# A change to a kernel

A Trainium2 kernel in Tile for eight cores. Each change is traced through the code before it is run; then its result is given, and at the end why.

## The inputs

From the reference program:

~~~python
D_MODEL = 1024
BATCH = 1
SEQ = 512
DEPTH = 1
RWKV_HEAD_DIM = 64
RWKV_HEADS = D_MODEL // (2 * RWKV_HEAD_DIM)
RWKV_WIDTH = RWKV_HEADS * RWKV_HEAD_DIM
DECAY_LORA = 64
ICLR_LORA = 64
GATE_LORA = 128
GN_EPS = 64e-5
N_DIR = 2
DA_HEAD_DIM = 64
DA_HEADS = D_MODEL // (4 * DA_HEAD_DIM)
DA_V_DIM = 2 * DA_HEAD_DIM
DA_QK_WIDTH = DA_HEADS * 2 * DA_HEAD_DIM
DA_V_WIDTH = DA_HEADS * DA_V_DIM
SUBLN_EPS = 1e-5
Q_BLOCK = 128
ROPE_THETA = 500000.0
ROPE_DIM = DA_HEAD_DIM // 4
D_FF = 4 * D_MODEL
PLE_DIM = 256
N_BRANCH = 2
RMS_EPS = 1e-6
RWKV_COLS = 3 * RWKV_WIDTH + N_DIR * DECAY_LORA + N_DIR * ICLR_LORA + GATE_LORA
DA_COLS = 2 * DA_QK_WIDTH + DA_V_WIDTH
GATE_COLS = N_BRANCH * D_MODEL
IN_COLS = RWKV_COLS + DA_COLS + GATE_COLS
kernel_name = "hybrid_rwkv7_diffattn_gated_encoder"
~~~

The reference program's inputs, by name, type and shape, before any split over the cores:

~~~text
x: bfloat16 [1, 512, 1024]
p: bfloat16 [1, 1, 512, 256]
norm_mix: bfloat16 [1, 1024]
w_in: bfloat16 [1, 1024, 5504]
shift_mu_prev: bfloat16 [1, 1920]
shift_mu_next: bfloat16 [1, 1920]
rwkv_w0: bfloat16 [1, 2, 512]
rwkv_w2: bfloat16 [1, 2, 64, 512]
rwkv_a0: bfloat16 [1, 2, 512]
rwkv_a2: bfloat16 [1, 2, 64, 512]
rwkv_g2: bfloat16 [1, 128, 512]
rwkv_k_k: bfloat16 [1, 512]
rwkv_k_a: bfloat16 [1, 512]
rwkv_r_k: bfloat16 [1, 8, 64]
rwkv_ln_w: bfloat16 [1, 512]
rwkv_ln_b: bfloat16 [1, 512]
rwkv_w_o: bfloat16 [1, 512, 1024]
da_lq1: bfloat16 [1, 64]
da_lk1: bfloat16 [1, 64]
da_lq2: bfloat16 [1, 64]
da_lk2: bfloat16 [1, 64]
da_subln_w: bfloat16 [1, 128]
da_w_o: bfloat16 [1, 512, 1024]
w_out: bfloat16 [1, 1024, 1024]
norm_ffn: bfloat16 [1, 1024]
w_ff1: bfloat16 [1, 1024, 4096]
w_ff2: bfloat16 [1, 4096, 1024]
norm_ple: bfloat16 [1, 1024]
w_ple_gate: bfloat16 [1, 1024, 1024]
w_ple_proj: bfloat16 [1, 256, 1024]
norm_final: bfloat16 [1024]
~~~

## The kernel

This version passes the check below. Parts that the changes do not touch are left out, as marked.

~~~python
import math
import numpy as np
import ml_dtypes
from concourse import mybir
import concourse.bass as bass
ALU = mybir.AluOpType
AF = mybir.ActivationFunctionType
BF = mybir.dt.bfloat16
F32 = mybir.dt.float32
ALL = ("core_a", "core_b", "hbm")
G8 = [list(range(8))]
def input_shard_spec():
    return {
        "x": (None, ALL, None),
        "p": (None, None, ALL, None),
        "rwkv_w0": (None, None, ALL),
        "rwkv_w2": (None, None, None, ALL),
        "rwkv_a0": (None, None, ALL),
        "rwkv_a2": (None, None, None, ALL),
        "rwkv_g2": (None, None, ALL),
        "rwkv_k_k": (None, ALL),
        "rwkv_k_a": (None, ALL),
# ... lines 23 to 28 left out
def _consts():
# ... lines 30 to 34 left out
    S, T = s[:, None], t[None, :]
    D = d[:, None]
    strict = np.where(D == 0, S < T, S > T).astype(np.float32)
    incl = np.where(D == 0, S <= T, S >= T).astype(np.float32)
    m4 = np.concatenate([strict, incl, strict, incl], axis=1)
    lv, lvt = [], []
    for l in (1, 2, 4, 8, 16, 32):
        same = (S // (2 * l)) == (T // (2 * l))
        lo = same & ((S // l) % 2 == 1) & ((T // l) % 2 == 0)
        hi = same & ((S // l) % 2 == 0) & ((T // l) % 2 == 1)
# ... lines 45 to 76 left out
def kernel(tc, ins, outs):
    nc = tc.nc
    PE, V, A, P, SP = nc.tensor, nc.vector, nc.scalar, nc.gpsimd, nc.sync
# ... lines 80 to 83 left out
    scanm_d = nc.inline_tensor(scanm_np)
    CE = math.exp(-0.5)
    with tc.sbuf_pool(name="sb", bufs=1) as sb, tc.psum_pool(name="ps", bufs=1) as pp:
        GROUPS = {
            "s0": ("loA", "hA"), "s1": ("hT", "f2_0"), "s2": ("w_gtb", "w_ff"), "s6": ("w_rw", "w_pg"), "s7": ("w_out", "fin"),
            "b0": ("thw", "lnv", "x1"), "b1": ("lw", "x2"), "b2": ("I_", "x3"), "b4": ("junk", "oo"),
            "d0": ("twd", "x1g"), "d1": ("tha", "n1_sq"), "d2": ("na", "x2g"), "d3": ("kf", "n2_sq"), "d4": ("sqk", "sq3"),
            "d5": ("dgk", "x3g"), "d6": ("kT", "mg"), "d7": ("warm", "mb"), "d8": ("prk", "dq"), "d10": ("e3", "yo"),
            "d11": ("sgd", "rv"), "f0": ("AM", "f1"), "f1": ("PTs", "fR0"), "t1": ("t1", "lno"), "t2": ("t2", "oR"),
            "zu": ("xn", "ZU"), "g0": ("ZR", "f2_1"), "g1": ("ZV", "f2_2"),
        }
        TAGS = {n: g for g, ns in GROUPS.items() for n in ns}
        ROT = {"Xr": 4, "Tmr": 4, "Umr": 4, "pe": 2, "u": 2, "dm": 2}
        def T(name, shape, dt=BF, rot=None):
            if rot:
                return sb.tile(shape, dt, name=name, tag=rot, bufs=ROT[rot])
            return sb.tile(shape, dt, name=name, tag=TAGS.get(name, name))
        def PS(tag, shape=(128, 512), dt=F32):
            return pp.tile(list(shape), dt, name="ps_" + tag, tag=tag, bufs={"r": 5, "o": 3}[tag])
        def nosync(after, before):
            tc.add_manual_dep(after.ins, before.ins.name,
                              mybir.DependencyInfo(mybir.DependencyClass.NoSync, mybir.DependencyReason.DATA), reason="order")
        tanhs = []
        def ld(dst, src, eng=SP):
            return eng.dma_start(out=dst, in_=src)
        def after(later, first):
            tc.add_manual_dep(later.ins, first.ins.name,
                              mybir.DependencyInfo(mybir.DependencyClass.Sync, mybir.DependencyReason.DATA), reason="queue")
            return later
        ET = mybir.EngineType
        with tc.manual_schedule(engines={ET.PE, ET.DVE, ET.Activation, ET.SP}):
            warm = T("warm", [128, 512])
            V.memset(warm[:], 0.0)
            psw = PS("o")
            for i in range(9):
                PE.matmul(psw[:], warm[:, 0:128], warm[:], start=True, stop=True)
            cst = T("cst", [128, big.shape[1]])
            pa = T("pa", [15, 128])
# ... lines 122 to 152 left out
            C = {k: cst[:, o:o + n] for k, (o, n) in offs.items()}
# ... lines 154 to 161 left out
            V.memset(ones[:], 1.0)
            m64 = T("m64", [64, 64])
            V.memset(m64[:], 1.0 / 64)
            m1024 = T("m1024", [128, 128])
            V.memset(m1024[:], 1.0 / 1024)
            m128 = T("m128", [128, 128])
            V.memset(m128[:], 1.0 / 128)
            scanm = T("scanm", [128, 512])
            V.memset(scanm[:], 1.0)
            V.memset(scanm[:, 0::64], 0.0)
            E1 = T("E1", [128, 8, 65])
            V.memset(E1[:, :, 0:1], 1.0)
            V.memset(E1[:, :, 64:65], 1.0)
            Pst = T("Pst", [128, 8, 64])
            V.memset(Pst[0:64, 0, :], 0.0)
            V.memset(Pst[64:128, 7, :], 0.0)
            def pad(name, M=128):
                u = T(name, [128, 514], rot="u")
                V.memset(u[0:M, 0:1], 0.0)
                V.memset(u[0:M, 513:514], 0.0)
                return u
            u_k, u_rv = pad("u_k", 64), pad("u_rv")
            ss = T("ss", [64, 1], F32)
            rs = T("rs", [64, 1], F32)
            junk = T("junk", [64, 1024])
            A.activation(junk[:], x_own[:], AF.Square, accum_out=ss[:])
            V.tensor_scalar(ss[:], ss[:], 1.0 / 1024, 1e-6, op0=ALU.mult, op1=ALU.add)
            P.tensor_tensor(rs[:], ss[:], nhalf[0:64, 0:1], op=ALU.pow)
            ps = PS("o", (128, 8), BF)
            PE.transpose(ps[:], pa[0:8, :], ident[0:8, 0:8])
            gmix = T("gmix", [128, 8], F32)
            V.tensor_copy(gmix[:], ps[:])
            epsc = T("epsc", [128, 4], F32)
            V.memset(epsc[:, 0:1], 64e-5)
            V.memset(epsc[:, 1:2], 1e-6)
            V.memset(epsc[:, 2:3], 1e-5)
            xn = T("xn", [64, 1024])
            V.tensor_scalar(xn[:], x_own[:], rs[:], None, op0=ALU.mult)
# ... lines 200 to 231 left out
            def wload(name, cols, k=8, src=None):
                t = T(name, [128, k, cols])
                ld(t[:], src)
                return t
# ... lines 236 to 269 left out
            MUP = {"wd": 8, "ad": 9, "gd": 10, "r": 40, "k": 41, "v": 42}
            MUN = {"wd": 11, "ad": 12, "gd": 13, "r": 43, "k": 44, "v": 45}
            KK, KA, LNW, LNB, RK, SUB, GF, GP, GO = 50, 51, 52, 53, 54, 14, 0, 8, 16
# ... lines 273 to 285 left out
            def cols(nm, sl):
                return (c0[sl, C0[nm]:C0[nm] + 1], pc[sl, MUP[nm]:MUP[nm] + 1], pc[sl, MUN[nm]:MUN[nm] + 1])
            def diag3(nm, base=None):
                out = []
                for j, col in enumerate(cols(nm, slice(0, 128))):
                    t = T(f"dg_{nm}{j}", [128, 128])
                    V.tensor_scalar(t[:], (ident if base is None else base[:]), col, None, op0=ALU.mult)
                    out.append(t[:])
                return out
            def diag_dup(nm):
                out = []
                for j, col in enumerate(cols(nm, slice(0, 64))):
                    t = T(f"dg_{nm}{j}", [64, 128])
                    V.tensor_scalar(t[:].rearrange("p (a b) -> p a b", a=2),
                                    ident[0:64, 0:64].unsqueeze(1).to_broadcast([64, 2, 64]), col, None, op0=ALU.mult)
                    out.append(t[:])
                return out
# ... lines 303 to 319 left out
            def proj_mm(ps, w, ks, M=128):
                for k in ks:
                    PE.matmul(ps[0:M, :].rearrange("p (r t) -> p r t", r=8), w[:, k, :], hTv[:, :, k, :],
                              start=(k == 0), stop=(k == 7))
            def shift(u, mats, rows, ps):
                for j, o in enumerate((1, 0, 2)):
                    PE.matmul(ps, mats[j], u[rows, o:o + 512], start=(j == 0), stop=(j == 2))
            def shift_lo(j, mats, tag="r"):
                ps = PS(tag)
                pv = ps[:].rearrange("p (r t) -> p r t", r=8)
                PE.matmul(pv, mats[0], loV[:, :, j, :], start=True, stop=False)
                PE.matmul(pv[:, :, 1:64], mats[1], loV[:, :, j, 0:63], start=False, stop=False)
                PE.matmul(pv[:, 1:8, 0:1], mats[1], loV[:, 0:7, j, 63:64], start=False, stop=False)
                PE.matmul(pv[:, :, 0:63], mats[2], loV[:, :, j, 1:64], start=False, stop=False)
                PE.matmul(pv[:, 0:7, 63:64], mats[2], loV[:, 1:8, j, 0:1], start=False, stop=True)
                return ps
            def ch(t):
                return t[:].rearrange("p (n c) -> p n c", n=8)
# ... lines 338 to 367 left out
            I_ = T("I_", [128, 512], F32)
# ... lines 369 to 378 left out
            WC = T("WC", [128, 8], F32)
            A.activation(WC[:], I_[:, 63::64], AF.Exp)
            dgk = T("dgk", [128, 4, 128])
            for t4 in range(4):
                V.tensor_scalar(dgk[:, t4, :], ident, rk4[:, t4:t4 + 1], None, op0=ALU.mult)
            ps_q = PS("o")
            proj_mm(ps_q, w_qk, range(0, 3))
            ps_b = PS("r")
            PE.matmul(ps_b[:], ones[:], dgk[:].rearrange("p a b -> p (a b)"), start=True, stop=True)
            proj_mm(ps_q, w_qk, range(3, 7))
            ZR = T("ZR", [128, 8, 2, 64])
            nbt = T("nbt", [128, 512])
            kkn = T("kkn", [128, 512])
            V.tensor_tensor(nbt[:], na[:], e3[:], op=ALU.mult)
            V.scalar_tensor_tensor(kkn[:], kT[:], pc[:, KK:KK + 1], ps_b[:], op0=ALU.mult, op1=ALU.mult)
            V.tensor_tensor(nbt[:], kkn[:], nbt[:], op=ALU.mult)
            hv = [slice(0, 64), slice(64, 128)]
            iv = [E1[0:64, :, 1:65], E1[64:128, :, 0:64]]
# ... lines 397 to 401 left out
            qk = T("qk", [128, 512])
            sgd = T("sgd", [128, 512])
            def quads(h):
                for j in range(4):
                    for lo_, hi in ((0, 64), (64, 128)):
                        yield j, h * 4 + j, lo_, hi, slice(j * 64, j * 64 + 64)
            def each():
                for n in range(8):
                    for d in range(2):
                        yield n, d * 64, d * 64 + 64
            def c4(ap):
                return ap.rearrange("p (n c) -> p n c", n=4)
            def bc(c, n=8):
                return c.unsqueeze(1).to_broadcast([128, n, 64])
            eye = C["eye2"]
            strict, incl = C["m4"][:, 0:64], C["m4"][:, 64:128]
            AB = T("AB", [128, 8, 64])
            Tm = T("Tm", [128, 8, 64])
            Um = T("Um", [128, 8, 64])
            pAB = []
            for h in range(2):
                pA = PS("r", (128, 256))
                for j, n, lo_, hi, cs in quads(h):
                    PE.matmul(pA[lo_:hi, cs], nbt[lo_:hi, n * 64:n * 64 + 64], ZR[lo_:hi, n, 0, :], start=True, stop=True)
                pB = PS("r", (128, 256))
                for j, n, lo_, hi, cs in quads(h):
                    PE.matmul(pB[lo_:hi, cs], ZR[lo_:hi, n, 0, :], nbt[lo_:hi, n * 64:n * 64 + 64], start=True, stop=True)
                pAB.append((pA, pB))
            def seed(h):
                hs = slice(h * 4, h * 4 + 4)
                pA, pB = pAB[h]
                V.tensor_tensor(AB[:, hs], c4(pA[:]), bc(strict, 4), op=ALU.mult)
                V.tensor_tensor(Tm[:, hs], c4(pB[:]), bc(C["ml"][:, 0:64], 4), op=ALU.mult)
                V.tensor_tensor(Tm[:, hs], Tm[:, hs], bc(eye, 4), op=ALU.add)
                V.transpose(Um[:, hs].rearrange("p n c -> p (n c)"), Tm[:, hs].rearrange("p n c -> p (n c)"))
            seed(0)
            kf = T("kf", [128, 512])
            kd = T("kd", [128, 512])
            kt = T("kt", [128, 512])
            prk = T("prk", [128, 512])
            nosync(P.tensor_scalar(kf[:], tha[:], hp[:, 2:3], hp[:, 3:4], op0=ALU.mult, op1=ALU.add), rk_pow)
            P.tensor_tensor(kd[:], kT[:], kf[:], op=ALU.mult)
            P.tensor_tensor(kt[:], kd[:], e3[:], op=ALU.mult)
            t1 = T("t1", [128, 512])
            t2 = T("t2", [128, 512])
            qr = T("qr", [64, 512])
            kr = T("kr", [64, 512])
            vd = T("vd_t", [128, 4, 128])
            vdT = T("vdT", [128, 512])
            AM = T("AM", [128, 8, 3, 64])
            ZV = T("ZV", [128, 8, 2, 64])
            Vt = T("Vt", [128, 8, 64])
            NBt = T("NBt", [128, 8, 64])
            KTt = T("KTt", [128, 8, 64])
            PTs = T("PTs", [128, 4, 512])
            gT = T("gT", [64, 512])
            bon = T("bon", [64, 512])
            gnA = T("gnA", [64, 512])
            gnB = T("gnB", [64, 512])
            S = {}
            def flat(t):
                return t[:].rearrange("p n c -> p (n c)")
            def f_v():
                ps_v = PS("r")
                shift(u_rv, dg["v"], slice(64, 128), ps_v[0:64, :])
                A.copy(vT[:], ps_v[0:64, :])
            def f_r():
                ps_r = PS("r")
                shift(u_rv, dg["r"], slice(0, 64), ps_r[:])
                A.copy(rT[:], ps_r[:])
                for h in hv:
                    P.tensor_tensor(ZR[h, :, 1, :], ch(rT)[h], iv[hv.index(h)], op=ALU.mult)
                P.tensor_tensor(prk[:], rT[:], kd[:], op=ALU.mult)
            def f_q():
                proj_mm(ps_q, w_qk, range(7, 8))
                A.copy(qk[:], ps_q[:])
            def f_rope():
                ps = PS("o")
                PE.matmul(ps[:], C["rotT"], qk[:], start=True, stop=True)
                V.tensor_tensor(t2[:], ps[:], C["sinT"], op=ALU.mult)
                P.tensor_tensor(t1[:], qk[:], C["cosT"], op=ALU.mult)
                P.tensor_tensor(qr[:], t1[0:64, :], t2[0:64, :], op=ALU.add)
                P.tensor_tensor(kr[:], t1[64:128, :], t2[64:128, :], op=ALU.add)
            def f_dv(ks):
                def f():
                    if ks[0] == 0:
                        S["dv"] = PS("o")
                    proj_mm(S["dv"], w_dv, ks)
                    if ks[-1] == 7:
                        A.copy(vdT[:], S["dv"][:])
                return f
            def f_dvt():
                ps = PS("o", (128, 512), BF)
                for tt in range(4):
                    PE.transpose(ps[:, tt * 128:tt * 128 + 128], vdT[:, tt * 128:tt * 128 + 128], ident)
                A.copy(vd[:].rearrange("p a b -> p (a b)"), ps[:])
            def f_am(i, src, idx, mask):
                def f():
                    ps = PS("r")
                    for n, lo_, hi in each():
                        PE.matmul(ps[lo_:hi, n * 64:n * 64 + 64], src[lo_:hi, n * 64:n * 64 + 64], ZR[lo_:hi, n, idx, :],
                                  start=True, stop=True)
                    V.tensor_tensor(AM[:, :, i, :], ch(ps), bc(mask), op=ALU.mult)
                return f
            def f_vt():
                ps = PS("r")
                for n, lo_, hi in each():
                    PE.matmul(ps[lo_:hi, n * 64:n * 64 + 64], vT[:, n * 64:n * 64 + 64], cen[:], start=True, stop=True)
                A.copy(flat(Vt), ps[:])
            def f_tr(dst, src):
                def f():
                    ps = PS("r", (128, 512), BF)
                    for n, lo_, hi in each():
                        PE.transpose(ps[lo_:hi, n * 64:n * 64 + 64], src(n, lo_, hi), ident[lo_:hi, lo_:hi])
                    A.copy(dst, ch(ps))
                return f
            def f_akv():
                ps = PS("r")
                for n, lo_, hi in each():
                    PE.matmul(ps[lo_:hi, n * 64:n * 64 + 64], AM[lo_:hi, n, 1, :], Vt[lo_:hi, n, :], start=True, stop=True)
                A.copy(ZV[:, :, 1, :], ch(ps))
            def f_gd():
                ps = shift_lo(2, dg["gd"], "o")
                A.activation(sgd[:], ps[:], AF.Tanh, scale=0.5)
                P.tensor_scalar(sgd[:], sgd[:], 0.5, 0.5, op0=ALU.mult, op1=ALU.add)
            def f_g2():
                ps = PS("o")
                PE.matmul(ps[0:64, :], g2[:], sgd[:], start=True, stop=True)
                A.copy(gT[:], ps[0:64, :])
                P.tensor_scalar(gnA[:], gT[:], pc[0:64, LNW:LNW + 1], None, op0=ALU.mult)
            def f_bon():
                ps = PS("o")
                PE.matmul(ps[0:64, :], rkw[:], prk[:], start=True, stop=True)
                V.tensor_tensor(bon[:], ps[0:64, :], vT[:], op=ALU.mult)
                V.scalar_tensor_tensor(gnB[:], bon[:], pc[0:64, LNB:LNB + 1], gT[:], op0=ALU.add, op1=ALU.mult)
            def f_sc(qt):
                def f():
                    S["s", qt] = PS("o")
                    PE.matmul(S["s", qt][:], qr[:, qt * 128:qt * 128 + 128], kr[:], start=True, stop=True)
                return f
            def f_mx(qt):
                def f():
                    mx = T(f"mx{qt}", [128, 1], F32)
                    V.reduce_max(mx[:], S["s", qt][:], axis=mybir.AxisListType.X)
                    V.tensor_scalar(mx[:], mx[:], -0.125, None, op0=ALU.mult)
                    pe = S["p", qt] = T(f"pe{qt}", [128, 512], rot="pe")
                    sm = S["m", qt] = T(f"sm{qt}", [128, 1], F32)
                    A.activation(pe[:], S["s", qt][:], AF.Exp, scale=0.125, bias=mx[:], accum_out=sm[:])
                return f
            def f_nm(qt):
                def f():
                    sm = S["m", qt]
                    dm = S["d", qt] = T(f"dm{qt}", [128, 128], rot="dm")
                    P.tensor_tensor(sm[:], sm[:], neg1[:], op=ALU.pow)
                    P.tensor_scalar(dm[:], ident, sm[:], None, op0=ALU.mult)
                return f
            def f_tp(qt):
                def f():
                    ps = PS("o")
                    for kt_ in range(4):
                        PE.matmul(ps[:, kt_ * 128:kt_ * 128 + 128], S["p", qt][:, kt_ * 128:kt_ * 128 + 128], S["d", qt][:],
                                  start=True, stop=True)
                    A.copy(PTs[:, :, qt * 128:qt * 128 + 128], ps[:].rearrange("p (a b) -> p a b", a=4))
                return f
            gates = T("gates", [128, 16, 64])
            GS = {}
            def f_gate(w, hf, i0, i1):
                def f():
                    if i0 == 0:
                        GS[hf] = PS("o")
                    ps = GS[hf]
                    for i in range(i0, i1):
                        m, k = i // 8, i % 8
                        PE.matmul(ps[:, m * 64:m * 64 + 64], w[:, k, m * 128:m * 128 + 128], hO[:, k, :], start=(k == 0), stop=(k == 7))
                    if i1 == 64 and hf:
                        f_gt(hf)
                return f
            def f_gt(hf):
                A.activation(gates[:, hf * 8:hf * 8 + 8].rearrange("p m t -> p (m t)"), GS[hf][:], AF.Tanh, scale=0.5)
            pph = T("pph", [128, 512])
            def f_pph():
                ps = PS("o", (128, 128), BF)
                for k in range(2):
                    PE.transpose(ps[:, k * 64:k * 64 + 64], p_own[:, k * 128:k * 128 + 128], ident[0:64, 0:64])
                pT = T("pT", [128, 128])
                A.copy(pT[:], ps[:])
                ps = PS("o")
                for m in range(8):
                    for k in range(2):
                        PE.matmul(ps[:, m * 64:m * 64 + 64], w_pp[:, k, m * 128:m * 128 + 128], pT[:, k * 64:k * 64 + 64],
                                  start=(k == 0), stop=(k == 1))
                A.activation(pph[:], ps[:], AF.Copy, scale=0.5)
            ls = T("ls", [128, 4], F32)
            lt = T("lt", [128, 2, 64], F32)
            def f_lam():
                P.tensor_tensor(lt[:], lam4[:, 0::2, :], lam4[:, 1::2, :], op=ALU.mult)
                V.reduce_sum(ls[:, 0:2], lt[:], axis=mybir.AxisListType.X)
                A.activation(ls[:, 0:2], ls[:, 0:2], AF.Exp)
                P.tensor_tensor(ls[:, 2:3], ls[:, 1:2], ls[:, 0:1], op=ALU.subtract)
                P.tensor_scalar(ls[:, 3:4], ls[:, 2:3], -0.2, None, op0=ALU.add)
            def gb(i0, i1):
                return f_gate(w_gtb, 1, i0, i1)
            def ga(i0, i1):
                return f_gate(w_gta, 0, i0, i1)
            fills = [
                [f_v, lambda: seed(1)],
                [f_tr(ZV[:, :, 0, :], lambda n, a, b: ZR[a:b, n, 0, :]), f_r],
                [f_vt, f_q],
                [f_am(1, kt, 0, strict), gb(0, 8)],
                [f_rope, gb(8, 20)],
                [f_akv, gb(20, 30)],
                [f_tr(NBt[:], lambda n, a, b: nbt[a:b, n * 64:n * 64 + 64]), gb(30, 40)],
                [f_tr(KTt[:], lambda n, a, b: kt[a:b, n * 64:n * 64 + 64]), gb(40, 50)],
                [f_sc(0), gb(50, 64)],
                [f_gd],
            ]
            Th, Uh = [Tm[:, 0:4, :], Tm[:, 4:8, :]], [Um[:, 0:4, :], Um[:, 4:8, :]]
            def pflat(ap):
                return ap.rearrange("p n c -> p (n c)")
            for li in range(1, 6):
                for h in range(2):
                    Tc = Th[h]
                    X = T(f"X{li}_{h}", [128, 4, 64], rot="Xr")
# ... lines 625 to 627 left out
                    if li > 1:
                        Uc = T(f"Um{li}_{h}", [128, 4, 64], rot="Umr")
                        V.transpose(pflat(Uc[:]), pflat(Tc))
                        Uh[h] = Uc[:]
                    Uc = Uh[h]
                    V.tensor_tensor(X[:], c4(ps[:]), bc(C["ml"][:, li * 64:li * 64 + 64], 4), op=ALU.mult)
                    for f in fills[(li - 1) * 2 + h]:
                        f()
                    src, lhs = (Tc, Uc) if li < 5 else (Uc, X)
                    psn = PS("r", (128, 256))
                    PE.matmul(psn[:], ident, pflat(src), start=True, stop=False)
                    for j, n, lo_, hi, cs in quads(h):
                        rhs = X[lo_:hi, j, :] if li < 5 else Uc[lo_:hi, j, :]
                        PE.matmul(psn[lo_:hi, cs], lhs[lo_:hi, j, :], rhs, start=False, stop=(j == 3))
                    Tn = T(f"Tm{li}_{h}", [128, 4, 64], rot="Tmr")
                    A.copy(Tn[:], c4(psn[:]))
                    if li < 5:
                        Th[h] = Tn[:]
                    else:
                        Uh[h] = Tn[:]
            f_am(0, nbt, 1, incl)()
            ZU = T("ZU", [128, 8, 2, 64])
            for q in range(2):
                ps = PS("r")
                for j in range(4):
                    n = q * 4 + j
                    for lo_, hi in ((0, 64), (64, 128)):
                        PE.matmul(ps[lo_:hi, j * 128:j * 128 + 128], Uh[q][lo_:hi, j, :],
                                  ZV[lo_:hi, n].rearrange("p a b -> p (a b)"), start=True, stop=True)
                if q:
                    A.copy(ZU[:, q * 4:q * 4 + 4].rearrange("p n a b -> p (n a b)"), ps[:])
                else:
                    V.tensor_copy(ZU[:, q * 4:q * 4 + 4].rearrange("p n a b -> p (n a b)"), ps[:])
            f_dv(range(0, 3))()
            f_mx(0)()
            f_nm(0)()
            psg = PS("r")
            for n, lo_, hi in each():
                PE.matmul(psg[lo_:hi, n * 64:n * 64 + 64], ZU[lo_:hi, n, 0, :], NBt[lo_:hi, n, :], start=True, stop=True)
            GT = T("GT", [128, 8, 64])
            V.tensor_tensor(GT[:], ch(psg), bc(eye), op=ALU.add)
            psh = PS("r")
            for n, lo_, hi in each():
                i = (7 - n) if lo_ else n
                if i < 7:
                    PE.matmul(psh[lo_:hi, i * 64:i * 64 + 64], NBt[lo_:hi, n, :], ZU[lo_:hi, n, 1, :], start=True, stop=False)
                    PE.matmul(psh[lo_:hi, i * 64:i * 64 + 64], KTt[lo_:hi, n, :], Vt[lo_:hi, n, :], start=False, stop=True)
            H = T("H", [128, 7, 64])
            A.copy(H[:].rearrange("p n c -> p (n c)"), psh[:, 0:448])
            QT = T("QT", [128, 8, 64])
            def f_qt():
                psq = PS("r")
                for n, lo_, hi in each():
                    PE.matmul(psq[lo_:hi, n * 64:n * 64 + 64], ZU[lo_:hi, n, 0, :], AM[lo_:hi, n, 0, :], start=True, stop=True)
                V.tensor_tensor(QT[:], ch(psq), ZR[:, :, 1, :], op=ALU.add)
            oT = T("oT", [128, 512])
            def f_pv():
                ps_o = PS("o")
                for kt_ in range(4):
                    PE.matmul(ps_o[:], vd[:, kt_, :], PTs[:, kt_, :], start=(kt_ == 0), stop=(kt_ == 3))
                A.copy(oT[:], ps_o[:])
            def f_pc2():
                ps = PS("o", (128, 24), BF)
                PE.transpose(ps[:], pa2[:], ident[0:24, 0:24])
                V.tensor_copy(pc2[:], ps[:])
            pc2 = T("pc2", [128, 24], F32)
            ones32 = T("ones32", [64, 128], F32)
            w_ff = T("w_ff", [128, 8192])
            w_f1 = w_ff[:, 0:4096].rearrange("p (k f) -> p k f", k=8)
            w_f2 = w_ff[:, 4096:8192].rearrange("p (k f) -> p k f", k=4)
            ld(w_f1, ins["w_ff1"][0].rearrange("(k p) f -> p k f", p=128))
            V.memset(ones32[:], 1.0)
            steps = [
                [f_sc(1), f_dv(range(3, 5))],
                [f_mx(1), f_nm(1), f_dv(range(5, 8)), f_tp(0)],
                [f_sc(2), f_dvt, f_g2],
                [f_mx(2), f_nm(2), f_sc(3), f_tp(1)],
                [f_mx(3), f_nm(3), f_qt],
                [f_tp(2), f_am(2, kt, 1, incl)],
                [f_tp(3)],
            ]
            Pse = T("Pse", [128, 7, 64])
            for i in range(7):
                if i == 0:
                    ph = H[:, 0, :]
                else:
                    psh = PS("r", (128, 64))
                    for lo_, hi, n in ((0, 64, i), (64, 128, 7 - i)):
                        PE.matmul(psh[lo_:hi, :], ident[lo_:hi, lo_:hi], H[lo_:hi, i, :], start=True, stop=False)
                        PE.matmul(psh[lo_:hi, :], GT[lo_:hi, n, :], Pse[lo_:hi, i, :], start=False, stop=True)
                    ph = psh[:]
                if i < 6:
                    V.tensor_scalar(Pse[:, i + 1, :], ph, WC[:, i:i + 1], None, op0=ALU.mult)
                    P.tensor_copy(Pst[0:64, i + 1, :], Pse[0:64, i + 1, :])
                    P.tensor_copy(Pst[64:128, 6 - i, :], Pse[64:128, i + 1, :])
                else:
                    V.tensor_scalar(Pst[0:64, 7, :], ph[0:64], WC[0:64, i:i + 1], None, op0=ALU.mult)
                    V.tensor_scalar(Pst[64:128, 0, :], ph[64:128], WC[64:128, i:i + 1], None, op0=ALU.mult)
                for f in steps[i]:
                    f()
            psy = PS("r")
            for n in (1, 2, 3, 4, 5, 6, 0, 7):
                o = psy[0:64, n * 64:n * 64 + 64]
                PE.matmul(o, ZU[:, n, 1, :], AM[:, n, 0, :], start=True, stop=False)
                PE.matmul(o, Vt[:, n, :], AM[:, n, 2, :], start=False, stop=False)
                PE.matmul(o, Pst[:, n, :], QT[:, n, :], start=False, stop=True)
            dq = T("dq", [64, 512])
            A.activation(dq[:], psy[0:64, :], AF.Square)
            f_pv()
            f_bon()
            f_pc2()
            f_lam()
            A.preload_act_table_set("natural_log_exp_and_others")
            def a2a(name, src, shape):
                t = T(name, shape)
                with tc.collective(replica_groups=G8, shared_outs=[t[:]], sems=1) as cc:
                    (r,) = cc.sems
                    inc = cc.remote_dma_broadcast_einops(t[:], src, remote_sem=r, rearrange="R p S f -> S p R f")
                    cc.wait_inc(r, inc, acquire=[t[:]])
                return t
            oR = a2a("oR", oT[:].rearrange("p (s f) -> p s f", s=8), [128, 8, 64])
            ps = PS("r")
            PE.matmul(ps[0:64, :], m64[:], dq[:], start=True, stop=True)
            lnv = T("lnv", [64, 512], F32)
            A.activation(lnv[:], ps[0:64, :], AF.Ln, bias=epsc[0:64, 0:1])
            rv = T("rv", [64, 512])
            A.activation(rv[:], lnv[:], AF.Exp, scale=-0.5)
            yo = T("yo", [64, 512])
            for i in range(0, 64, 32):
                ga(i, i + 32)()
            od = T("od", [128, 4, 64])
            V.scalar_tensor_tensor(od[:], oR[:, 1::2, :], ls[:, 3:4], oR[:, 0::2, :], op0=ALU.mult, op1=ALU.add)
            oq = T("oq", [128, 256])
            odf = od[:].rearrange("p a b -> p (a b)")
            V.tensor_tensor(oq[:], odf, odf, op=ALU.mult)
            V.tensor_tensor(yo[:], psy[0:64, :], rv[:], op=ALU.mult)
            V.tensor_tensor(yo[:], yo[:], gnA[:], op=ALU.mult)
            yo_ev = V.tensor_tensor(yo[:], yo[:], gnB[:], op=ALU.add)
            yR = a2a("yR", yo[:].rearrange("p (s f) -> p s f", s=8), [64, 8, 64])
            after(ld(w_f2, ins["w_ff2"][0].rearrange("(k p) f -> p k f", p=128)), yo_ev)
            ps = PS("o")
            PE.matmul(ps[:, 0:256], m128[:], oq[:], start=True, stop=True)
            lno = T("lno", [128, 256], F32)
            A.activation(lno[:], ps[:, 0:256], AF.Ln, bias=epsc[:, 2:3])
            A.activation(lno[:], lno[:], AF.Exp, scale=-0.5)
            A.preload_act_table_set("exp_and_others")
            f_gt(0)
            on = T("on", [128, 4, 64])
            V.scalar_tensor_tensor(on[:].rearrange("p a b -> p (a b)"), odf, hp[:, 4:5], lno[:], op0=ALU.mult, op1=ALU.mult)
            ps = PS("o")
            for m in range(8):
                for k in range(4):
                    PE.matmul(ps[:, m * 64:m * 64 + 64], w_do[:, k, m * 128:m * 128 + 128], on[:, k, :], start=(k == 0), stop=(k == 3))
            mb = T("mb", [128, 512])
            V.scalar_tensor_tensor(mb[:], gates[:, 8:16].rearrange("p m t -> p (m t)"), 1.0, ps[:], op0=ALU.add, op1=ALU.mult)
            yP = T("yP", [128, 4, 64])
            V.tensor_copy(yP[0:64], yR[:, 0::2, :])
            A.copy(yP[64:128], yR[:, 1::2, :])
            ps = PS("r")
            for m in range(8):
                for k in range(4):
                    PE.matmul(ps[:, m * 64:m * 64 + 64], w_ro[:, k, m * 128:m * 128 + 128], yP[:, k, :], start=(k == 0), stop=(k == 3))
            mg = T("mg", [128, 512])
            V.scalar_tensor_tensor(mg[:], gates[:, 0:8].rearrange("p m t -> p (m t)"), 1.0, ps[:], op0=ALU.add, op1=ALU.mult)
            V.tensor_tensor(mg[:], mg[:], mb[:], op=ALU.add)
        def small_mm(w, rhs):
            ps = PS("r")
            for m in range(8):
                for k in range(8):
                    PE.matmul(ps[:, m * 64:m * 64 + 64], w[:, k, m * 128:m * 128 + 128], rhs[:, k * 64:k * 64 + 64],
                              start=(k == 0), stop=(k == 7))
            return ps
        def meansq(name, xf):
            sq = T(name + "_sq", [128, 512])
            A.activation(sq[:], xf[:], AF.Square)
            ps = PS("o", (128, 64))
            for k in range(8):
                PE.matmul(ps[:], m1024[:], sq[:, k * 64:k * 64 + 64], start=(k == 0), stop=(k == 7))
            return ps
        def gcol(c):
            return pc2[:, c:c + 8].unsqueeze(2).to_broadcast([128, 8, 64])
        def bt(t):
            return t[:].unsqueeze(1).to_broadcast([128, 8, 64])
        x1 = T("x1", [128, 512], F32)
        x1g = T("x1g", [128, 512])
        hA = T("hA", [128, 2, 8, 256])
        with tc.collective(replica_groups=G8, shared_outs=[hA[:]], sems=2) as cc:
            incs = []
            for hf in range(2):
                ps = PS("r", (128, 256))
                hs = slice(hf * 256, hf * 256 + 256)
                for m in range(4):
                    c = (hf * 4 + m) * 128
                    for k in range(8):
                        PE.matmul(ps[:, m * 64:m * 64 + 64], w_out[:, k, c:c + 128], mg[:, k * 64:k * 64 + 64],
                                  start=(k == 0), stop=(k == 7))
                V.scalar_tensor_tensor(x1[:, hs], ps[:], 0.5, xT[:, hs], op0=ALU.mult, op1=ALU.add)
                x1g_ev = V.tensor_tensor(x1g[:, hs].rearrange("p (m t) -> p m t", m=4), x1[:, hs].rearrange("p (m t) -> p m t", m=4),
                                gcol(GF)[:, hf * 4:hf * 4 + 4, :], op=ALU.mult)
                incs.append(cc.remote_dma_broadcast_einops(hA[:, hf], x1g[:, hs], remote_sem=cc.sems[hf], repeat="R p f -> S p R f"))
            for hf in range(2):
                cc.wait_inc(cc.sems[hf], incs[hf], acquire=[hA[:, hf]])
        f_pph()
        w_pg = T("w_pg", [128, 8, 1024])
        after(ld(w_pg[:], ins["w_ple_gate"][0].rearrange("(k p) f -> p k f", p=128)), x1g_ev)
        ps = meansq("n1", x1)
        r2 = T("r2", [128, 64], F32)
        V.tensor_scalar(r2[:], ps[:], 1e-6, None, op0=ALU.add)
        V.reciprocal(r2[:], r2[:])
        hAv = hA[:].rearrange("p h r (k t) -> p h r k t", k=4)
        f1 = T("f1", [128, 4, 512])
        pf = [PS("r") for m in range(4)]
        for hf in range(2):
# ... lines 841 to 844 left out
        for m in range(4):
            A.activation(f1[:, m, :], pf[m][:], AF.Relu)
            V.tensor_tensor(f1[:, m, :], f1[:, m, :], f1[:, m, :], op=ALU.mult)
        PCS = [(0, 4), (4, 6), (6, 8)]
        fR = [T(f"fR{i}", [128, 8, (b - a) * 64]) for i, (a, b) in enumerate(PCS)]
        f2 = [T(f"f2_{i}", [128, 8, b - a, 64]) for i, (a, b) in enumerate(PCS)]
        with tc.collective(replica_groups=G8, shared_outs=[t[:] for t in fR], sems=3) as cc:
            incs = []
            for i, (a, b) in enumerate(PCS):
                for m in range(a, b):
                    ps = PS("o" if m % 2 else "r")
                    for k in range(4):
                        f_mm = PE.matmul(ps[:], w_f2[:, k, m * 128:m * 128 + 128], f1[:, k, :], start=(k == 0), stop=(k == 3))
                    if m % 2:
                        A.copy(f2[i][:, :, m - a, :], ch(ps))
                    else:
                        V.tensor_copy(f2[i][:, :, m - a, :], ch(ps))
                incs.append(cc.remote_dma_broadcast_einops(fR[i][:], f2[i][:].rearrange("p s m t -> p s (m t)"),
                                                           remote_sem=cc.sems[i], rearrange="R p S f -> S p R f"))
            for i in range(3):
                cc.wait_inc(cc.sems[i], incs[i], acquire=[fR[i][:]])
        x2g = T("x2g", [128, 512])
        x2 = T("x2", [128, 512], F32)
        x2p = T("x2p", [128, 512], F32)
        sq2 = T("n2_sq", [128, 512])
        ps2 = PS("o", (64, 4))
        pg = [PS("r", (128, 256)) for _ in range(2)]
        def v4(ap):
            return ap.rearrange("p (m t) -> p m t", m=4)
        for i, (a, b) in enumerate(PCS):
# ... lines 875 to 877 left out
            for r in range(8):
                mm = PE.matmul(ps[:], ident, fR[i][:, r, :], start=(r == 0), stop=(r == 7))
                if r == 0:
                    nosync(mm, f_mm)
            def vm(ap):
                return ap.rearrange("p (m t) -> p m t", t=64)
            V.tensor_tensor(vm(x2[:, hs]), vm(ps[:]), r2[:].unsqueeze(1).to_broadcast([128, b - a, 64]), op=ALU.mult)
            V.tensor_tensor(x2[:, hs], x2[:, hs], x1[:, hs], op=ALU.add)
            A.activation(sq2[:, hs], x2[:, hs], AF.Square)
            V.tensor_tensor(vm(x2g[:, hs]), vm(x2[:, hs]), gcol(GP)[:, a:b, :], op=ALU.mult)
            P.tensor_tensor(x2p[:, hs], x2[:, hs], pph[:, hs], op=ALU.add)
            for mh in range(2):
                for m in range(4):
                    for k in range(a, b):
                        c = (mh * 4 + m) * 128
                        PE.matmul(pg[mh][:, m * 64:m * 64 + 64], w_pg[:, k, c:c + 128], x2g[:, k * 64:k * 64 + 64],
                                  start=(k == 0 and m == 0), stop=(k == 7 and m == 3))
                if mh == 0:
# ... lines 896 to 902 left out
        ps = PS("o", (128, 64))
# ... lines 904 to 908 left out
        sq3 = T("sq3", [128, 512])
        x3g = T("x3g", [128, 512])
# ... lines 911 to 940 left out
~~~

## The check

Each version is built for the chip and then run in the instruction-level simulator with its race detector on. The run must end, and the outputs must be finite and agree with the reference within bounds. A version can fail by a data race, a semaphore race, a deadlock, NaN or inf, wrong values, a read of memory that it has not written, or a refusal by the build. The simulator fills memory that was never written with NaN and refuses most reads of bytes that still belong to an earlier tile. Tile gives a tile its slot at its first write; tiles of one tag take their slots in the order in which the code first writes them, while other ready work may be reordered; a deadlock over slots is found when the kernel is built.

## Change 1, to the kernel above

~~~diff
--- before.py
+++ after.py
@@ -87,13 +87,13 @@
         GROUPS = {
             "s0": ("loA", "hA"), "s1": ("hT", "f2_0"), "s2": ("w_gtb", "w_ff"), "s6": ("w_rw", "w_pg"), "s7": ("w_out", "fin"),
             "b0": ("thw", "lnv", "x1"), "b1": ("lw", "x2"), "b2": ("I_", "x3"), "b4": ("junk", "oo"),
-            "d0": ("twd", "x1g"), "d1": ("tha", "n1_sq"), "d2": ("na", "x2g"), "d3": ("kf", "n2_sq"), "d4": ("sqk", "sq3"),
-            "d5": ("dgk", "x3g"), "d6": ("kT", "mg"), "d7": ("warm", "mb"), "d8": ("prk", "dq"), "d10": ("e3", "yo"),
+            "d0": ("twd", "dq", "x1g"), "d1": ("tha", "n1_sq"), "d2": ("na", "x2g"), "d3": ("kf", "n2_sq"), "d4": ("sqk", "sq3"),
+            "d5": ("dgk", "x3g"), "d6": ("kT", "mg"), "d7": ("warm", "mb"), "d8": ("prk",), "d10": ("e3", "yo"),
             "d11": ("sgd", "rv"), "f0": ("AM", "f1"), "f1": ("PTs", "fR0"), "t1": ("t1", "lno"), "t2": ("t2", "oR"),
             "zu": ("xn", "ZU"), "g0": ("ZR", "f2_1"), "g1": ("ZV", "f2_2"),
         }
         TAGS = {n: g for g, ns in GROUPS.items() for n in ns}
-        ROT = {"Xr": 4, "Tmr": 4, "Umr": 4, "pe": 2, "u": 2, "dm": 2}
+        ROT = {"Xr": 4, "Tmr": 4, "Umr": 4, "pe": 4, "u": 2, "dm": 4}
         def T(name, shape, dt=BF, rot=None):
             if rot:
                 return sb.tile(shape, dt, name=name, tag=rot, bufs=ROT[rot])
@@ -172,9 +172,6 @@
             E1 = T("E1", [128, 8, 65])
             V.memset(E1[:, :, 0:1], 1.0)
             V.memset(E1[:, :, 64:65], 1.0)
-            Pst = T("Pst", [128, 8, 64])
-            V.memset(Pst[0:64, 0, :], 0.0)
-            V.memset(Pst[64:128, 7, :], 0.0)
             def pad(name, M=128):
                 u = T(name, [128, 514], rot="u")
                 V.memset(u[0:M, 0:1], 0.0)
@@ -441,7 +438,7 @@
             prk = T("prk", [128, 512])
             nosync(P.tensor_scalar(kf[:], tha[:], hp[:, 2:3], hp[:, 3:4], op0=ALU.mult, op1=ALU.add), rk_pow)
             P.tensor_tensor(kd[:], kT[:], kf[:], op=ALU.mult)
-            P.tensor_tensor(kt[:], kd[:], e3[:], op=ALU.mult)
+            kt_op = P.tensor_tensor(kt[:], kd[:], e3[:], op=ALU.mult)
             t1 = T("t1", [128, 512])
             t2 = T("t2", [128, 512])
             qr = T("qr", [64, 512])
@@ -456,8 +453,6 @@
             PTs = T("PTs", [128, 4, 512])
             gT = T("gT", [64, 512])
             bon = T("bon", [64, 512])
-            gnA = T("gnA", [64, 512])
-            gnB = T("gnB", [64, 512])
             S = {}
             def flat(t):
                 return t[:].rearrange("p n c -> p (n c)")
@@ -528,12 +523,10 @@
                 ps = PS("o")
                 PE.matmul(ps[0:64, :], g2[:], sgd[:], start=True, stop=True)
                 A.copy(gT[:], ps[0:64, :])
-                P.tensor_scalar(gnA[:], gT[:], pc[0:64, LNW:LNW + 1], None, op0=ALU.mult)
             def f_bon():
                 ps = PS("o")
                 PE.matmul(ps[0:64, :], rkw[:], prk[:], start=True, stop=True)
                 V.tensor_tensor(bon[:], ps[0:64, :], vT[:], op=ALU.mult)
-                V.scalar_tensor_tensor(gnB[:], bon[:], pc[0:64, LNB:LNB + 1], gT[:], op0=ALU.add, op1=ALU.mult)
             def f_sc(qt):
                 def f():
                     S["s", qt] = PS("o")
@@ -541,12 +534,15 @@
                 return f
             def f_mx(qt):
                 def f():
-                    mx = T(f"mx{qt}", [128, 1], F32)
+                    mx = S["x", qt] = T(f"mx{qt}", [128, 1], F32)
                     V.reduce_max(mx[:], S["s", qt][:], axis=mybir.AxisListType.X)
                     V.tensor_scalar(mx[:], mx[:], -0.125, None, op0=ALU.mult)
+                return f
+            def f_ex(qt):
+                def f():
                     pe = S["p", qt] = T(f"pe{qt}", [128, 512], rot="pe")
                     sm = S["m", qt] = T(f"sm{qt}", [128, 1], F32)
-                    A.activation(pe[:], S["s", qt][:], AF.Exp, scale=0.125, bias=mx[:], accum_out=sm[:])
+                    A.activation(pe[:], S["s", qt][:], AF.Exp, scale=0.125, bias=S["x", qt][:], accum_out=sm[:])
                 return f
             def f_nm(qt):
                 def f():
@@ -594,7 +590,7 @@
             ls = T("ls", [128, 4], F32)
             lt = T("lt", [128, 2, 64], F32)
             def f_lam():
-                P.tensor_tensor(lt[:], lam4[:, 0::2, :], lam4[:, 1::2, :], op=ALU.mult)
+                nosync(P.tensor_tensor(lt[:], lam4[:, 0::2, :], lam4[:, 1::2, :], op=ALU.mult), kt_op)
                 V.reduce_sum(ls[:, 0:2], lt[:], axis=mybir.AxisListType.X)
                 A.activation(ls[:, 0:2], ls[:, 0:2], AF.Exp)
                 P.tensor_tensor(ls[:, 2:3], ls[:, 1:2], ls[:, 0:1], op=ALU.subtract)
@@ -610,10 +606,10 @@
                 [f_am(1, kt, 0, strict), gb(0, 8)],
                 [f_rope, gb(8, 20)],
                 [f_akv, gb(20, 30)],
-                [f_tr(NBt[:], lambda n, a, b: nbt[a:b, n * 64:n * 64 + 64]), gb(30, 40)],
-                [f_tr(KTt[:], lambda n, a, b: kt[a:b, n * 64:n * 64 + 64]), gb(40, 50)],
-                [f_sc(0), gb(50, 64)],
-                [f_gd],
+                [f_tr(NBt[:], lambda n, a, b: nbt[a:b, n * 64:n * 64 + 64]), gb(30, 42), f_lam],
+                [f_tr(KTt[:], lambda n, a, b: kt[a:b, n * 64:n * 64 + 64]), f_am(2, kt, 1, incl), gb(42, 50)],
+                [f_am(0, nbt, 1, incl), gb(50, 64)],
+                [f_dv(range(0, 3)), f_sc(0)],
             ]
             Th, Uh = [Tm[:, 0:4, :], Tm[:, 4:8, :]], [Um[:, 0:4, :], Um[:, 4:8, :]]
             def pflat(ap):
@@ -645,7 +641,6 @@
                         Th[h] = Tn[:]
                     else:
                         Uh[h] = Tn[:]
-            f_am(0, nbt, 1, incl)()
             ZU = T("ZU", [128, 8, 2, 64])
             for q in range(2):
                 ps = PS("r")
@@ -658,9 +653,8 @@
                     A.copy(ZU[:, q * 4:q * 4 + 4].rearrange("p n a b -> p (n a b)"), ps[:])
                 else:
                     V.tensor_copy(ZU[:, q * 4:q * 4 + 4].rearrange("p n a b -> p (n a b)"), ps[:])
-            f_dv(range(0, 3))()
+            f_dv(range(3, 6))()
             f_mx(0)()
-            f_nm(0)()
             psg = PS("r")
             for n, lo_, hi in each():
                 PE.matmul(psg[lo_:hi, n * 64:n * 64 + 64], ZU[lo_:hi, n, 0, :], NBt[lo_:hi, n, :], start=True, stop=True)
@@ -674,6 +668,10 @@
                     PE.matmul(psh[lo_:hi, i * 64:i * 64 + 64], KTt[lo_:hi, n, :], Vt[lo_:hi, n, :], start=False, stop=True)
             H = T("H", [128, 7, 64])
             A.copy(H[:].rearrange("p n c -> p (n c)"), psh[:, 0:448])
+            f_ex(0)()
+            f_dv(range(6, 8))()
+            f_gd()
+            f_nm(0)()
             QT = T("QT", [128, 8, 64])
             def f_qt():
                 psq = PS("r")
@@ -697,16 +695,31 @@
             w_f2 = w_ff[:, 4096:8192].rearrange("p (k f) -> p k f", k=4)
             ld(w_f1, ins["w_ff1"][0].rearrange("(k p) f -> p k f", p=128))
             V.memset(ones32[:], 1.0)
+            def f_y(*ns):
+                def f():
+                    if "y" not in S:
+                        S["y"] = PS("r")
+                    for n in ns:
+                        o = S["y"][0:64, n * 64:n * 64 + 64]
+                        PE.matmul(o, ZU[:, n, 1, :], AM[:, n, 0, :], start=True, stop=False)
+                        PE.matmul(o, Vt[:, n, :], AM[:, n, 2, :], start=False, stop=False)
+                        if n < 7:
+                            PE.matmul(o, Pse[64:128, 7 - n, :], QT[64:128, n, :], start=False, stop=(n == 0))
+                        if n:
+                            PE.matmul(o, Pse[0:64, n, :], QT[0:64, n, :], start=False, stop=True)
+                return f
+            def pre_ln():
+                A.preload_act_table_set("natural_log_exp_and_others")
             steps = [
-                [f_sc(1), f_dv(range(3, 5))],
-                [f_mx(1), f_nm(1), f_dv(range(5, 8)), f_tp(0)],
-                [f_sc(2), f_dvt, f_g2],
-                [f_mx(2), f_nm(2), f_sc(3), f_tp(1)],
-                [f_mx(3), f_nm(3), f_qt],
-                [f_tp(2), f_am(2, kt, 1, incl)],
-                [f_tp(3)],
+                [],
+                [f_qt, f_sc(1)],
+                [f_mx(1), f_ex(1), f_nm(1), f_sc(2)],
+                [f_mx(2), f_ex(2), f_nm(2), f_sc(3), f_y(3, 4)],
+                [f_mx(3), f_ex(3), f_nm(3), pre_ln, f_tp(0), f_y(2, 5)],
+                [f_dvt, f_tp(1), f_y(1, 6)],
+                [f_y(0, 7)],
             ]
-            Pse = T("Pse", [128, 7, 64])
+            Pse = T("Pse", [128, 8, 64])
             for i in range(7):
                 if i == 0:
                     ph = H[:, 0, :]
@@ -716,28 +729,24 @@
                         PE.matmul(psh[lo_:hi, :], ident[lo_:hi, lo_:hi], H[lo_:hi, i, :], start=True, stop=False)
                         PE.matmul(psh[lo_:hi, :], GT[lo_:hi, n, :], Pse[lo_:hi, i, :], start=False, stop=True)
                     ph = psh[:]
-                if i < 6:
-                    V.tensor_scalar(Pse[:, i + 1, :], ph, WC[:, i:i + 1], None, op0=ALU.mult)
-                    P.tensor_copy(Pst[0:64, i + 1, :], Pse[0:64, i + 1, :])
-                    P.tensor_copy(Pst[64:128, 6 - i, :], Pse[64:128, i + 1, :])
-                else:
-                    V.tensor_scalar(Pst[0:64, 7, :], ph[0:64], WC[0:64, i:i + 1], None, op0=ALU.mult)
-                    V.tensor_scalar(Pst[64:128, 0, :], ph[64:128], WC[64:128, i:i + 1], None, op0=ALU.mult)
+                V.tensor_scalar(Pse[:, i + 1, :], ph, WC[:, i:i + 1], None, op0=ALU.mult)
                 for f in steps[i]:
                     f()
-            psy = PS("r")
-            for n in (1, 2, 3, 4, 5, 6, 0, 7):
-                o = psy[0:64, n * 64:n * 64 + 64]
-                PE.matmul(o, ZU[:, n, 1, :], AM[:, n, 0, :], start=True, stop=False)
-                PE.matmul(o, Vt[:, n, :], AM[:, n, 2, :], start=False, stop=False)
-                PE.matmul(o, Pst[:, n, :], QT[:, n, :], start=False, stop=True)
+            psy = S["y"]
             dq = T("dq", [64, 512])
             A.activation(dq[:], psy[0:64, :], AF.Square)
+            f_tp(2)()
+            ps = PS("r")
+            PE.matmul(ps[0:64, :], m64[:], dq[:], start=True, stop=True)
+            lnv = T("lnv", [64, 512], F32)
+            A.activation(lnv[:], ps[0:64, :], AF.Ln, bias=epsc[0:64, 0:1])
+            rv = T("rv", [64, 512])
+            A.activation(rv[:], lnv[:], AF.Exp, scale=-0.5)
+            f_tp(3)()
             f_pv()
+            f_g2()
             f_bon()
             f_pc2()
-            f_lam()
-            A.preload_act_table_set("natural_log_exp_and_others")
             def a2a(name, src, shape):
                 t = T(name, shape)
                 with tc.collective(replica_groups=G8, shared_outs=[t[:]], sems=1) as cc:
@@ -746,23 +755,17 @@
                     cc.wait_inc(r, inc, acquire=[t[:]])
                 return t
             oR = a2a("oR", oT[:].rearrange("p (s f) -> p s f", s=8), [128, 8, 64])
-            ps = PS("r")
-            PE.matmul(ps[0:64, :], m64[:], dq[:], start=True, stop=True)
-            lnv = T("lnv", [64, 512], F32)
-            A.activation(lnv[:], ps[0:64, :], AF.Ln, bias=epsc[0:64, 0:1])
-            rv = T("rv", [64, 512])
-            A.activation(rv[:], lnv[:], AF.Exp, scale=-0.5)
             yo = T("yo", [64, 512])
-            for i in range(0, 64, 32):
-                ga(i, i + 32)()
+            ga(0, 64)()
+            f_pph()
             od = T("od", [128, 4, 64])
             V.scalar_tensor_tensor(od[:], oR[:, 1::2, :], ls[:, 3:4], oR[:, 0::2, :], op0=ALU.mult, op1=ALU.add)
             oq = T("oq", [128, 256])
             odf = od[:].rearrange("p a b -> p (a b)")
             V.tensor_tensor(oq[:], odf, odf, op=ALU.mult)
             V.tensor_tensor(yo[:], psy[0:64, :], rv[:], op=ALU.mult)
-            V.tensor_tensor(yo[:], yo[:], gnA[:], op=ALU.mult)
-            yo_ev = V.tensor_tensor(yo[:], yo[:], gnB[:], op=ALU.add)
+            V.scalar_tensor_tensor(yo[:], yo[:], pc[0:64, LNW:LNW + 1], bon[:], op0=ALU.mult, op1=ALU.add)
+            yo_ev = V.scalar_tensor_tensor(yo[:], yo[:], pc[0:64, LNB:LNB + 1], gT[:], op0=ALU.add, op1=ALU.mult)
             yR = a2a("yR", yo[:].rearrange("p (s f) -> p s f", s=8), [64, 8, 64])
             after(ld(w_f2, ins["w_ff2"][0].rearrange("(k p) f -> p k f", p=128)), yo_ev)
             ps = PS("o")
@@ -827,7 +830,6 @@
                 incs.append(cc.remote_dma_broadcast_einops(hA[:, hf], x1g[:, hs], remote_sem=cc.sems[hf], repeat="R p f -> S p R f"))
             for hf in range(2):
                 cc.wait_inc(cc.sems[hf], incs[hf], acquire=[hA[:, hf]])
-        f_pph()
         w_pg = T("w_pg", [128, 8, 1024])
         after(ld(w_pg[:], ins["w_ple_gate"][0].rearrange("(k p) f -> p k f", p=128)), x1g_ev)
         ps = meansq("n1", x1)
~~~

### Trace

1. The hunks in diff order.
- `GROUPS`: `dq` moves from d8 to d0, between `twd` and `x1g`. The d11 entry `("sgd", "rv")` is unchanged. `ROT` gives `pe` and `dm` 4 slots.
- `Pst` and its memsets go.
- `kt_op` names an existing Pool multiply.
- `gnA` and `gnB` go. `f_g2` and `f_bon` lose the operations that wrote them.
- `f_mx` is split into `f_mx` and `f_ex`. `f_lam` gains a NoSync edge.
- `fills` takes in `f_lam`, `f_am(2,...)`, `f_am(0,...)` and `f_dv(0..2)`. `f_gd` leaves it.
- After ZU come `f_dv(3..5)` and `f_mx(0)`. After H come `f_ex(0)`, `f_dv(6..7)`, `f_gd` and `f_nm(0)`.
- `f_y` replaces the final psy loop. `steps` is rebuilt and `Pse` grows to 8 columns.
- After the scan: `dq`, `f_tp(2)`, the Ln/Exp chain into `rv`, `f_tp(3)`, `f_pv`, `f_g2`, `f_bon`, `f_pc2`.
- `ga(0, 64)` and `f_pph` come before `od`. The `yo` arithmetic is folded into two fused operations.

2. Does `Pse` cover every read that `Pst` used to serve? Trip i writes column i+1 on all partitions, so columns 1 to 7 are written at i = 0 to 6. At i = 3, `f_y(3, 4)` reads upper columns 4 and 3 and lower columns 3 and 4, all written. At i = 4, n = 2 and 5 need columns 5 and 2. At i = 6, n = 0 reads upper 7 and n = 7 reads lower 7. Column 0 is never read: `if n < 7` bounds 7-n to at least 1, and `if n` skips lower 0. The old mapping `Pst[64:128, 6 - i] = Pse[64:128, i + 1]` equals upper 7-n. Values and initialisation close.

3. Are the accumulation flags complete? Each n opens with `start=True` on its own 64 columns. The last matmul stops it: upper for n = 0, lower for the others. The groups of psy are sequential on PE, in disjoint columns, so an earlier group whose bits are cleared has already finished accumulating.

4. May the two half-height products meet in PSUM? `Pse[64:128, 7 - n, :]` uses row tile 64 and `Pse[0:64, n, :]` uses row tile 0. They follow each other directly, both into `S["y"][0:64, ...]`: the same bank, quadrants and addresses. The Trainium skill's page "PSUM — Partial Sum Buffer" says that two TensorE writes from different row tiles of one tiling mode into one bank × quadrant collide, and that software must keep them apart. Queue order is therefore not enough here. The old loop used K = 128 and had no such pair. This is a real hazard on the chip; whether the simulator reports it is not shown. It remains a possible fault.

5. Do the PSUM slots suffice? For `o` (3 banks): `ps_q` ends at `f_q`, and `GS[1]` ends at `gb(50, 64)`. Then `S["dv"]` and `S["s",0]` are live together. `f_ex(0)` frees the second and `f_dv(6..7)` the first before `f_gd`. Later, one score tile and one transient are live, and then `GS[0]` with the two tiles of `f_pph`. For `r` (5 banks): `S["y"]` lives from i = 3 until `yo`, beside transients. Nothing blocks here.

6. Do the rotating tiles suffice? `f_ex` writes pe0 after H, pe1 at i = 2, pe2 at i = 3 and pe3 at i = 4, all before `f_tp(0)`. Four are live and there are four slots; `dm` is the same. SBUF grows by 2 × 1024 + 2 × 256 bytes, plus small amounts, against three removed 1024-byte tiles; that is small.

7. Are the moved producers early enough? `f_am(2, kt, 1, incl)` at fill 7 reads `ZR[..., 1, :]`, which `f_r` wrote in fill 1. `f_dvt` at i = 5 follows the `vdT` copy. `f_lam` at fill 6 follows `kt_op`. The folded formula gives (y·rv·LNW + bon + LNB)·gT, which equals y·rv·(gT·LNW) + (bon + LNB)·gT, so the values agree.

8. The moved tags: is each shared slot free when its next tile is first written? `dq` on d0 follows `twd`, whose name suggests the early decay path, with its uses in lines left out. `prk` is alone on d8 and `f_bon` reads it late without conflict. `lnv` on b0 follows `thw`, likewise left out. The remaining moved pair is `sgd` and `rv` on d11. `T` passes `tag=TAGS.get(name, name)` into a pool with `bufs=1`, so d11 has a single slot.

9. When is `sgd` last read? `f_gd` writes it after H. Its reader is `f_g2`: `PE.matmul(ps[0:64, :], g2[:], sgd[:], start=True, stop=True)`. Before the change, `f_g2` ran in `steps[2]`, well ahead of `rv`. Now the order is:
- `A.activation(rv[:], lnv[:], AF.Exp, scale=-0.5)`
- `f_tp(3)()`
- `f_pv()`
- `f_g2()`

The first write of `rv` must wait for the release of `sgd`, and that release depends on all accessors of `sgd`, including this later matmul.

10. Could the `f_g2` matmul run before `rv` and let it pass? The code sits under `tc.manual_schedule(engines={ET.PE, ET.DVE, ET.Activation, ET.SP})`, so PE and ScalarE keep the written order.
- On PE, the `f_g2` matmul follows the four matmuls of `f_pv`.
- Those read `PTs[:, kt_, :]`, every column, including columns 384 to 511 of each block, which `f_tp(3)` writes.
- That write is `A.copy(PTs[:, :, qt * 128:qt * 128 + 128], ...)`, which stands on ScalarE after the `rv` activation.

The circle is: `rv` waits for the slot of `sgd`; the slot waits for the `f_g2` matmul; that matmul stands behind `f_pv` on PE; `f_pv` waits for the `f_tp(3)` copy; the copy stands behind `rv` on ScalarE. No other slot or engine choice breaks it, since d11 has one buffer and both queues are fixed. This is certain on every schedule.

11. Remaining places. `gT` is written by the `f_g2` copy before `f_bon` and `yo`. `f_pph` writes `pph` before `x2p`. `pre_ln` comes after `f_ex(3)`, and the ScalarE work up to the Ln is copies and Square. None of these is met before the circle.

12. Weighing. The row-tile pair of step 4 is possible and would only appear in a run. The slot circle on d11 is certain and is found when the kernel is built. The forecast is a deadlock between `rv` and `sgd`.

Verdict before the run: it deadlocks (chance of passing: 3 in 100).

### Result

The version deadlocked.

~~~text
concourse.bass_interp.DeadlockException: Deadlock detected!
Tile rv_1267 (needed by I-1268, InstActivation from kernel.py::744) is waiting for a slot of tag 'd11' of pool 'sb' (bufs=1); all of that tag's slots are held by sgd_454.
If the tiles on a line above must be live at the same time, raise bufs= for their tag or give some of them another tag.
Core 0, ins I-1274, InstTensorCopy from kernel.py::560 deadlocked waiting for instruction I-1268, InstActivation from kernel.py::744 to start in instruction I-1274
Core 0, ins I-1276, InstMatmult from kernel.py::685 deadlocked waiting for instruction I-1274, InstTensorCopy from kernel.py::560 to complete in instruction I-1276
Core 0, ins I-1277, InstMatmult from kernel.py::685 deadlocked waiting for instruction I-1274, InstTensorCopy from kernel.py::560 to complete in instruction I-1277
Core 0, ins I-1277, InstMatmult from kernel.py::685 deadlocked waiting for instruction I-1276, InstMatmult from kernel.py::685 to start in instruction I-1277
Core 0, ins I-1278, InstMatmult from kernel.py::685 deadlocked waiting for instruction I-1277, InstMatmult from kernel.py::685 to start in instruction I-1278
Core 0, ins I-1280, InstTensorCopy from kernel.py::686 deadlocked waiting for instruction I-1279, InstMatmult from kernel.py::685 to complete in instruction I-1280
Core 0, ins I-1280, InstTensorCopy from kernel.py::686 deadlocked waiting for instruction I-
~~~

## Trying a fix

Steps 9 and 10 found this fault: `rv_1267` waits for d11, held by `sgd_454`; the copy I-1274 stands behind I-1268, and `f_pv` waits for it. A repair must part `rv` from `sgd`. Tag d1 costs no space: `tha` ends likely before it, `n1_sq` follows it.

~~~diff
--- before.py
+++ after.py
@@ -88,7 +88,7 @@
             "s0": ("loA", "hA"), "s1": ("hT", "f2_0"), "s2": ("w_gtb", "w_ff"), "s6": ("w_rw", "w_pg"), "s7": ("w_out", "fin"),
             "b0": ("thw", "lnv", "x1"), "b1": ("lw", "x2"), "b2": ("I_", "x3"), "b4": ("junk", "oo"),
-            "d0": ("twd", "dq", "x1g"), "d1": ("tha", "n1_sq"), "d2": ("na", "x2g"), "d3": ("kf", "n2_sq"), "d4": ("sqk", "sq3"),
+            "d0": ("twd", "dq", "x1g"), "d1": ("tha", "rv", "n1_sq"), "d2": ("na", "x2g"), "d3": ("kf", "n2_sq"), "d4": ("sqk", "sq3"),
             "d5": ("dgk", "x3g"), "d6": ("kT", "mg"), "d7": ("warm", "mb"), "d8": ("prk",), "d10": ("e3", "yo"),
-            "d11": ("sgd", "rv"), "f0": ("AM", "f1"), "f1": ("PTs", "fR0"), "t1": ("t1", "lno"), "t2": ("t2", "oR"),
+            "d11": ("sgd",), "f0": ("AM", "f1"), "f1": ("PTs", "fR0"), "t1": ("t1", "lno"), "t2": ("t2", "oR"),
             "zu": ("xn", "ZU"), "g0": ("ZR", "f2_1"), "g1": ("ZV", "f2_2"),
         }
~~~

The last printed read of `tha` makes `kf`, long before `rv`; `rv` is last read by the first `yo` product, before `n1_sq` is written. Both `rv` and `n1_sq` take 1024 bytes a partition, so d1 need not grow. A left-out reader of `tha` is a small risk. The larger one is what the deadlock hid: the row-tile pair in `f_y`, which this patch leaves, or a PSUM slot. Passing is still the likelier outcome. Chance of passing: 82 in 100.

The patched version failed with a data race.

~~~text
concourse.bass_interp.WorkerRaceCondition: Worker process crashed during simulation: 1 (exit code 1), 2 (exit code 1), 3 (exit code 1), 4 (exit code 1), 5 (exit code 1), 6 (exit code 1), 7 (exit code 1), 8 (exit code 1)
Worker 1 raised bass_rust.PsumBankConflict: PSUM bank conflict (core 0): PE WRITE(ps_r_1178) and the earlier PE WRITE(ps_r_1178) both use PSUM bank 4, partitions 0-31, and nothing orders them: the earlier instruction is PE instruction #1228 and engine PE is only synchronized with PE instructions through #1220. PSUM collision: two Tensor Engine matmuls from different row tiles (stationary operands at SBUF partitions 64 and 0, tiling mode 64x64) write the same PSUM bank quadrant (partitions 0-63 and 0-63) without ordering. The PE array runs different row tiles of one tiling mode concurrently; on [cut]
[cut]
~~~

### A second try, on top of the first

The run shows that the first fault is gone: the version built, and a fault it hid, the possible one of step 4, now shows. The message, cut after "on", names two PE writes of `ps_r_1178` in bank 4, from row tiles 64 and 0. They are the two K = 64 products in `f_y`: `Pse[64:128, 7 - n, :]`, then `Pse[0:64, n, :]`, both into `S["y"][0:64, ...]`. They replaced the old K = 128 product, and queue order does not part row tiles of one tiling mode. A repair must give each n one product over 128 partitions, so both halves must stand in column n. Writing the upper half to column 6 - i does that without the Pool copies. The scan then reads column n for both halves, because its upper n is 7 - i. Lower column 0 and upper column 7 need zeros. No other printed product added by the change has such a pair.

~~~diff
--- before.py
+++ after.py
@@ -704,8 +704,5 @@
                         PE.matmul(o, ZU[:, n, 1, :], AM[:, n, 0, :], start=True, stop=False)
                         PE.matmul(o, Vt[:, n, :], AM[:, n, 2, :], start=False, stop=False)
-                        if n < 7:
-                            PE.matmul(o, Pse[64:128, 7 - n, :], QT[64:128, n, :], start=False, stop=(n == 0))
-                        if n:
-                            PE.matmul(o, Pse[0:64, n, :], QT[0:64, n, :], start=False, stop=True)
+                        PE.matmul(o, Pse[:, n, :], QT[:, n, :], start=False, stop=True)
                 return f
             def pre_ln():
@@ -721,4 +718,6 @@
             ]
             Pse = T("Pse", [128, 8, 64])
+            V.memset(Pse[0:64, 0, :], 0.0)
+            V.memset(Pse[64:128, 7, :], 0.0)
             for i in range(7):
                 if i == 0:
@@ -728,7 +727,8 @@
                     for lo_, hi, n in ((0, 64, i), (64, 128, 7 - i)):
                         PE.matmul(psh[lo_:hi, :], ident[lo_:hi, lo_:hi], H[lo_:hi, i, :], start=True, stop=False)
-                        PE.matmul(psh[lo_:hi, :], GT[lo_:hi, n, :], Pse[lo_:hi, i, :], start=False, stop=True)
+                        PE.matmul(psh[lo_:hi, :], GT[lo_:hi, n, :], Pse[lo_:hi, n, :], start=False, stop=True)
                     ph = psh[:]
-                V.tensor_scalar(Pse[:, i + 1, :], ph, WC[:, i:i + 1], None, op0=ALU.mult)
+                V.tensor_scalar(Pse[0:64, i + 1, :], ph[0:64], WC[0:64, i:i + 1], None, op0=ALU.mult)
+                V.tensor_scalar(Pse[64:128, 6 - i, :], ph[64:128], WC[64:128, i:i + 1], None, op0=ALU.mult)
                 for f in steps[i]:
                     f()
~~~

All three products of each n now span 128 partitions, as in the passing kernel, so no two row tiles meet in psy. Columns 3 and 4 are complete at i = 3, 2 and 5 at i = 4, 1 and 6 at i = 5, 0 and 7 at i = 6, each before its `f_y`. The scan finds its halves written one trip earlier. No space is added. The remaining risk is another fault later in the run, hidden until now; passing is likely. Chance of passing: 87 in 100.

The patched version passed the check.

The pass confirms that the circle and the row-tile conflict are gone in the simulator; the patched version was not run on a chip. Both patches cure. "A repair must part `rv` from `sgd`" is too strong: calling `f_g2` before the `rv` activation would also break the circle. "A repair must give each n one product" is too strong as well: separate banks or a real wait between the products would also part them. Given up: the single full-height multiply into `Pse` per trip, now two, and two memsets return. Sharing d1 guessed that no left-out line reads `tha` late.

## Why change 1 failed

Tag `d11` has one slot, and Tile releases a slot only after all accessors of the tile in it. In the kernel before the change the same pair shared `d11`, but `f_g2` ran in `steps[2]`, before `rv`.

The second fault has the rule of the Trainium skill's page "PSUM — Partial Sum Buffer" that step 4 names. The old psy loop kept clear of it with one K = 128 product per n.

On a chip. The build stops while the instructions are being ordered, so no program exists and nothing reaches a chip.

The trace in hindsight. The forecast was right. Steps 9 and 10 decided it. The printed message confirms the links from `f_pv` back to `rv`; the link from the `f_g2` matmul to `f_pv` rests on the code.

The last sentence of step 11 does not hold for `pre_ln`, which stands in `steps[4]`, before the `rv` activation; nothing turns on it. Step 8 rested on left-out lines for `twd` and `thw`. Step 4 named a second fault, the half-height products into the same two quadrants of one bank, for n = 1 to 6. The build of change 1 stopped before it; the run after the first try reported it. The patched version does not have it: `PE.matmul(o, Pse[:, n, :], QT[:, n, :], start=False, stop=True)` uses all 128 rows.

To carry over. When a change moves the last reader of a tile in a shared one-slot tag, check whether this reader still comes before the next tile's first write. If it does not, follow both through the manually ordered queues to see whether the reader depends on something behind that write. When it splits a matmul by rows, check that the halves do not write one PSUM bank and quadrant from different row tiles with nothing to order them.
